# A change to a kernel

A Trainium2 kernel in Tile. Each change is traced through the code before it is run; then its result is given, and at the end why.

## The inputs

From the reference program:

~~~python
D_MODEL = 1024
BATCH = 1
SEQ = 512
DEPTH = 1
MEM_LEN = 256
RMS_EPS = 1e-6
SB_HEADS = 16
SB_HEAD_DIM = 64
SB_WIDTH = SB_HEADS * SB_HEAD_DIM
SB_BLOCK = 128
SSM_EXPAND = 2
SSM_INNER = SSM_EXPAND * D_MODEL
SSM_HEAD_DIM = 64
SSM_HEADS = SSM_INNER // SSM_HEAD_DIM
SSM_GROUPS = 4
SSM_STATE = 128
SSM_CONV = 4
SSM_CHUNK = 128
SSM_CONV_DIM = SSM_INNER + 2 * SSM_GROUPS * SSM_STATE
XA_HEADS = 4
XA_HEAD_DIM = D_MODEL // XA_HEADS
FFN_HIDDEN = ((8 * D_MODEL + 767) // 768) * 256
IN_SIZES = (SB_WIDTH, SB_WIDTH, SB_WIDTH, SSM_INNER, SSM_CONV_DIM, SSM_HEADS, D_MODEL, D_MODEL)
IN_WIDTH = 3 * SB_WIDTH + SSM_INNER + SSM_CONV_DIM + SSM_HEADS + 2 * D_MODEL
D_MIX = D_MODEL
ATT_HEADS = 8
ATT_KV_HEADS = 2
ATT_HEAD_DIM = 64
WINDOW = 128
ATT_BLOCK = 128
GLA_HEADS = 4
GLA_DK = 64
GLA_DV = 128
GLA_GATE_RANK = 16
GLA_TAU = 16.0
GLA_CHUNK = 64
PEER_HEADS = 8
PEER_QDIM = 256
N_KEYS = 128
N_EXPERTS = N_KEYS * N_KEYS
PEER_TOPK = 16
PEER_BLOCK = 128
NORM_EPS = 1e-6
def setup_inputs(seed=0):
    out = dict(first_inputs(seed))
    for name, value in second_inputs(seed + 1).items():
        if name != "x":
            out[name + "_2"] = value
    return out
def setup_inputs(seed=0):
    import zlib
    import numpy as np
    out = dict(_drawn_inputs(seed))
    spreads = {}
    factors = {'conv_b': 6.051,
     'g_ssm_norm': 4.271,
     'g_post_mix': 3.417,
     'g_pre_xa': 4.412,
     'g_mem': 2.973,
     'g_post_xa': 4.338,
     'g_pre_ffn': 4.05,
     'g_post_ffn': 5.765,
     'b_ada_2': 7.166,
     'norm1_w_2': 8.0,
     'attn_sinks_2': 35.856,
     'gla_gate_up_2': 2.737,
     'gla_gate_bias_2': 8.0,
     'gla_norm_w_2': 8.0,
     'norm2_w_2': 8.0,
     'peer_wq_2': 7.557,
     'peer_subkeys_2': 7.551,
     'peer_u_2': 8.0,
     'peer_v_2': 7.494,
     'final_norm_w_2': 7.352}
    for name, (base, spread) in spreads.items():
        noise = np.random.default_rng([zlib.crc32(name.encode()), seed]).standard_normal(out[name].shape)
        drawn = base * np.exp(spread * noise) if base else spread * noise
        out[name] = __import__('jax').numpy.asarray(drawn.astype(out[name].dtype))
    for name, factor in factors.items():
        out[name] = (out[name] * factor).astype(out[name].dtype)
    return out
~~~

## The kernel

This version passes the check below. Parts that the changes do not touch are left out, as marked.

~~~python
from contextlib import ExitStack
import numpy as np
import concourse.bass as bass
import concourse.tile as tile
from concourse import bacc, mybir
from concourse.bass_utils import run_bass_kernel_spmd
F32 = mybir.dt.float32
F32R = mybir.dt.float32r
BF = mybir.dt.bfloat16
I32 = mybir.dt.int32
U32 = mybir.dt.uint32
AF = mybir.ActivationFunctionType
OP = mybir.AluOpType
AX = mybir.AxisListType
PSUM = bass.MemoryType.PSUM
DRAM = bass.MemoryType.DRAM
S, D, T4 = 512, 1024, 4
EPS = 1e-6
NEG = -1e30
HID = 2816
NHID = HID // 128
TOPK = 16
NPK = 8
class Split:
    def __init__(self, hi, lo):
        self.hi, self.lo = hi, lo
    def __getitem__(self, idx):
        return Split(self.hi[idx], self.lo[idx])
class Kern:
    def __init__(self, tc, ctx, ins, out):
        self.tc, self.nc, self.I, self.out, self.pend, self.early = tc, tc.nc, ins, out, [], []
        pool = lambda **k: ctx.enter_context(tc.tile_pool(**k))
# ... lines 33 to 39 left out
        self.ident = self.cp.tile([128, 128], F32, name="ident")
        self.negh = self.cp.tile([128, 1], F32, name="negh")
        nc.vector.memset(self.negh, -0.5)
    def big(self, pool):
        return Split(pool.tile([128, 8, 512], F32R, name="hi"), pool.tile([128, 8, 512], F32R, name="lo"))
    def open_norm(self, ctx, bufs=2):
        self.rows = ctx.enter_context(self.tc.tile_pool(name="rows", bufs=bufs, reuse_waits="tile"))
    def sub(self, out, a, b):
        self.nc.vector.tensor_tensor(out, a, b, op=OP.subtract)
    def mul(self, out, a, b):
        self.nc.vector.tensor_tensor(out, a, b, op=OP.mult)
    def add(self, out, a, b):
        self.nc.vector.tensor_tensor(out, a, b, op=OP.add)
    def stt(self, out, a, s, b, op0, op1):
        return self.nc.vector.scalar_tensor_tensor(out, a, s, b, op0=op0, op1=op1)
    def act(self, out, in_, f, **k):
        return self.nc.scalar.activation(out, in_, f, **k)
    def psum(self):
        return self.pa.tile([128, 512], F32, name="pa")
    def gsum(self):
        return self.pg.tile([128, 512], F32, name="pg")
    def row_dma(self, t, src, n, eng=None):
        (eng or self.nc.gpsimd).dma_start(t, bass.AP(tensor=src.tensor, offset=src.offset, ap=[[0, 128], [1, n]]))
    def row(self, name, eng=None):
        t = self.rows.tile([128, D], F32, name="row")
        self.row_dma(t, self.I[name], D, eng)
        return t
    def split_to(self, dst, src, scale=None):
        if scale is None:
            self.hi_last = self.act(dst.hi, src, AF.Copy)
            return self.nc.vector.tensor_tensor(dst.lo, src, dst.hi.bitcast(F32), op=OP.subtract)
        else:
            self.act(dst.hi, src, AF.Copy, scale=scale)
            self.stt(dst.lo, src, scale, dst.hi.bitcast(F32), OP.mult, OP.subtract)
    def wload(self, src, n=1024):
        s = self.wp.tile([128, 1024], F32, name="ws", bufs=4)
        self.nc.sync.dma_start(s[:, :n], src)
        return s[:, :n]
    def wsplit(self, s, pool=None, lo_pool=False, dst=None):
        pool = pool or self.wp
        n = s.shape[-1]
        if dst is not None:
            w = Split(*(t.rearrange("p a b -> p (a b)") for t in (dst.hi, dst.lo)))
        else:
            w = Split(pool.tile([128, 1024], F32R, name="wh")[:, :n], pool.tile([128, 1024], F32R, name="wl")[:, :n])
        self.split_last = self.act(w.hi, s, AF.Copy)
        eng = self.nc.gpsimd if lo_pool else self.nc.vector
        eng.tensor_tensor(w.lo, s, w.hi.bitcast(F32), op=OP.subtract)
        return w
    def weight(self, src, n=1024, pool=None, lo_pool=False):
        return self.wsplit(self.wload(src, n), pool, lo_pool)
    def mm3(self, ps, a, b, first, last):
        mm = self.nc.tensor.matmul
        mm(ps, a.hi, b.hi, start=first, stop=False)
        mm(ps, a.hi, b.lo, start=False, stop=False)
        mm(ps, a.lo, b.hi, start=False, stop=last)
    def tmode(self, ps, w, hT, m=128, nk=8, first=True, last=True):
        for k in range(nk):
            self.mm3(ps, w[:, k * m:(k + 1) * m], hT[:, k, :], first and k == 0, last and k == nk - 1)
    def staggered(self, ws, hT):
        pss = [self.gsum() for _ in ws]
        for h in range(2):
            for i, w in enumerate(ws):
                self.tmode(pss[i][:, h * 256:h * 256 + 256], w, hT[:, :, h * 256:h * 256 + 256])
                if i in (0, 1 if h else len(ws) - 1):
                    self.flush()
        return pss
    def nmode(self, ps, ws, hT, tt, k0=0, first=True, last=True):
        n = 2 * len(ws)
        for k in range(n):
            w = ws[k // 2][:, (k % 2) * 512:(k % 2 + 1) * 512]
            self.mm3(ps, hT[:, k0 + k, tt * 128:(tt + 1) * 128], w, first and k == 0, last and k == n - 1)
    def rstd(self, parts, n, pool=None):
        nc = self.nc
        ss = self.sm.tile([128, 4], F32, name="ss", bufs=6)
        for i, p in enumerate(parts):
            junk = (pool or self.rows).tile([128, p.shape[-1]], BF, name="junk", bufs=1)
            self.sq_last = self.act(junk, p, AF.Square, accum_out=ss[:, i:i + 1])
        if len(parts) == 2:
            nc.gpsimd.tensor_tensor(ss[:, 0:1], ss[:, 0:1], ss[:, 1:2], op=OP.add)
        nc.gpsimd.tensor_scalar(ss[:, 2:3], ss[:, 0:1], 1.0 / n, EPS, op0=OP.mult, op1=OP.add)
        self.pow_last = nc.gpsimd.tensor_tensor(ss[:, 3:4], ss[:, 2:3], self.negh, op=OP.pow)
        return ss[:, 3:4]
    def transpose_split(self, src, dst, tt, k0=0, nk=8):
        for h in range(0, nk, 4):
            p = self.psum()
            for j in range(4):
                self.nc.tensor.transpose(p[:, j * 128:(j + 1) * 128], src[:, (h + j) * 128:(h + j + 1) * 128], self.ident)
            self.tr_last = self.split_to(dst[:, k0 + h:k0 + h + 4, tt * 128:(tt + 1) * 128], p.rearrange("p (k t) -> p k t", k=4))
    def norm_rows(self, x, row, shift=None, keep=None):
        r = self.rstd([x], D)
        h = keep if keep is not None else self.rows.tile([128, D], F32, name="hn", bufs=2)
        self.stt_last = self.stt(h, x, r, row, OP.mult, OP.mult)
        if shift is not None:
            self.add(h, h, shift)
        return h
    def norm_T(self, x, row, dst, tt, shift=None, keep=None, wait=False):
        self.pend.append((self.norm_rows(x, row, shift, keep), dst, tt))
        if not wait:
            self.flush()
    def flush(self):
        if self.pend:
            self.transpose_split(*self.pend.pop(0))
    def post_norm(self, pss, row, x):
        r = self.rstd(pss, D)
        for i, p in enumerate(pss):
            sl = slice(i * 512, (i + 1) * 512)
            self.stt(p, p, r, row[:, sl], OP.mult, OP.mult)
            self.add(x[:, sl], x[:, sl], p)
    def log1p(self, pool, e, out, shape, tag):
        nc = self.nc
        s = pool.tile(shape, F32, name=tag + "s", bufs=1)
        q = pool.tile(shape, F32, name=tag + "q", bufs=1)
# ... lines 153 to 161 left out
def stick_breaking(K, hT, oT, wv, fill):
    tc, nc, I = K.tc, K.nc, K.I
    with ExitStack() as st:
        p1 = st.enter_context(tc.tile_pool(name="sb1", bufs=1, reuse_waits="tile"))
        p2 = st.enter_context(tc.tile_pool(name="sb2", bufs=2, reuse_waits="tile"))
        mask = p1.tile([128, 512], F32, name="sbm")
        strict = p1.tile([128, 128], F32, name="strict")
# ... lines 169 to 171 left out
        v = p1.tile([128, T4, 1024], F32, name="v")
        kls = []
        for i in range(2):
            kls.append(p1.tile([128, 2, 512], F32R, name=f"kl{i}"))
            nc.gpsimd.memset(kls[i].bitcast(F32), 0.0)
        Pt = []
        for i in range(3):
            t = p1.tile([128, 513], F32, name=f"P{i}")
# ... lines 180 to 189 left out
        def project(hp, nm):
            ps = K.gsum()
            K.tmode(ps, K.weight(I["w_" + nm][hp]), hT)
            t = p2.tile([128, 2, 512], F32R, name=nm + "2")
# ... lines 194 to 204 left out
        def weights(h):
# ... lines 206 to 209 left out
            for tb in range(4):
# ... lines 211 to 216 left out
                be = p2.tile([128, n], F32, name=f"be{tb}", bufs=3)
                om = p2.tile([128, 512], F32, name="om")
                K.act(om[:, lo:], pz[:, lo:], AF.Sigmoid, scale=-0.125)
                K.act(be, pz[:, lo:], AF.Sigmoid, scale=0.125)
                P = Pt[cnt % 3]
# ... lines 222 to 228 left out
        def turn(h, rows, scs):
            for sc in scs:
                pt = K.psum()
                for tb in range(sc, 4):
                    nc.tensor.transpose(pt[:, tb * 128:(tb + 1) * 128], rows[tb][:, sc * 128:(sc + 1) * 128], K.ident)
                w = wT[h, sc] = p2.tile([128, 512 - sc * 128], F32, name=f"wT{sc}")
                if sc % 2:
                    nc.vector.tensor_copy(w, pt[:, sc * 128:])
                else:
                    K.act(w, pt[:, sc * 128:], AF.Copy)
        def values(hp):
            po = K.gsum()
            for sc in range(4):
                for j in range(2):
                    h = 2 * hp + j
                    nc.tensor.matmul(po[half[j], sc * 128:], v[:, sc, h * 64:h * 64 + 64], wT.pop((h, sc)), start=(sc == 0), stop=(sc == 3))
            K.split_to(oT[:, hp, :], po)
# ... lines 246 to 248 left out
        for h in range(18):
# ... lines 250 to 257 left out
            if 0 < h < 17:
                turn(h - 1, rows.pop(h - 1), (2, 3))
            if h < 16 and h % 2 == 0:
                fill(h // 2)
def ssd_steps(K, hT, p):
    tc, nc, I = K.tc, K.nc, K.I
    scr = K.dp.tile([32, 512], F32, name="scr_acs")
    scr2 = K.dp.tile([32, 4], F32, name="scr_cd")
    nat = p.tile([128, 4, 128], F32, name="nat")
    cd = p.tile([128, 32, 4], F32, name="cd")
    with tc.tile_pool(name="dtp", bufs=1, reuse_waits="tile") as pd:
        reset = pd.tile([32, 512], F32, name="reset")
        nc.gpsimd.dma_start(reset, I["reset"][:32])
        hv = pd.tile([32, 2], F32, name="hv")
        nc.gpsimd.dma_start(hv[:, 0:1], I["dt_bias"])
        nc.gpsimd.dma_start(hv[:, 1:2], I["a_log"])
        na = pd.tile([32, 1], F32, name="na")
# ... lines 275 to 279 left out
        xd = pd.tile([32, 512], F32, name="xd")
        ed = pd.tile([32, 512], F32, name="ed")
        stk = pd.tile([128, 512], F32, name="stk")
# ... lines 283 to 285 left out
        l1 = pd.tile([32, 512], F32, name="l1")
# ... lines 287 to 290 left out
        acs = pd.tile([32, 512], F32, name="acs")
# ... lines 292 to 308 left out
def ssd(K, hT, acc, steps, last, merge):
    scr, nat, cd = steps
    tc, nc, I = K.tc, K.nc, K.I
    with ExitStack() as st:
        p1 = st.enter_context(tc.tile_pool(name="sd1", bufs=1, reuse_waits="tile"))
        amask = p1.tile([128, 128], F32, name="amask")
        nc.gpsimd.dma_start(amask, I["ssd_mask"])
        cw = p1.tile([128, 24, 4], F32, name="cw")
        nc.gpsimd.dma_start(cw, I["conv_w"])
        cb = p1.tile([128, 24], F32, name="cb")
# ... lines 319 to 321 left out
        dskip = p1.tile([128, 32], F32, name="dskip")
        K.row_dma(dskip, I["d_skip"], 32)
        p2 = st.enter_context(tc.tile_pool(name="sd2", bufs=2, reuse_waits="tile"))
        def conv(w, f, out):
            ps = K.gsum()
            K.tmode(ps, w, hT)
            t = p2.tile([128, 512], F32, name="cv")
            K.act(t, ps, AF.Identity, scale=cw[:, f, 3:4], bias=cb[:, f:f + 1])
            for d in (1, 2, 3):
                K.stt(t[:, d:], ps[:, :512 - d], cw[:, f, 3 - d:4 - d], t[:, d:], OP.mult, OP.add)
            h = p2.tile([128, 512], F32, name="th")
            K.act(h, t, AF.Tanh)
            K.stt(out, h, 1.0, t, OP.add, OP.mult)
        def bc(ap, n):
            return ap[:, :, None].to_broadcast([128, ap.shape[1], n])
        v8 = lambda t: t.rearrange("p (e d) -> p e d", e=8)
        def front(g):
            d = {}
            d["BT"] = p2.tile([128, 512], F32, name="BT")
            d["CT"] = p2.tile([128, 512], F32, name="CT")
            d["xn"] = p2.tile([128, 4, 512], F32, name="xn")
            d["sz"] = p1.tile([128, 4, 512], F32, name="sz")
# ... lines 344 to 347 left out
            for i in range(4):
                xsT = p2.tile([128, 512], F32, name="xsT")
# ... lines 350 to 357 left out
            for tt in range(T4):
                ps = K.gsum()
                K.nmode(ps, ws, hT, tt)
                h = p2.tile([128, 512], F32, name="th")
# ... lines 362 to 364 left out
        def chunk(g, c, d, S0, yT, grow):
# ... lines 366 to 369 left out
            ab = p2.tile([128, 8, 128], F32, name="ab")
# ... lines 371 to 374 left out
            cbt = p2.tile([128, 256], F32, name="cbt")
            K.act(cbt[:, 128:], pc[:, 128:256], AF.Copy)
            K.mul(cbt[:, :128], pc[:, :128], amask)
            E = p2.tile([128, 8, 128], F32, name="E")
# ... lines 379 to 383 left out
            if c < 3:
                xw = p2.tile([128, 512], F32, name="xw", bufs=1)
# ... lines 386 to 388 left out
                S1 = p2.tile([128, 512], F32, name="St")
# ... lines 390 to 394 left out
            xc_ = p2.tile([128, 512], F32, name="xc")
# ... lines 396 to 399 left out
            if c > 0:
                pyo = K.psum()
                nc.tensor.matmul(pyo, CT[:, sl], S0, start=True, stop=True)
                ty = p2.tile([128, 512], F32, name="ty", bufs=1)
# ... lines 404 to 413 left out
        def branch(g, yT):
            ws = {}
            for m in range(8):
                ps = K.gsum()
                for i in range(m, min(8, m + 3)):
                    if i not in ws:
                        ws[i] = K.weight(I["w_br_ssm"][g, i], 512, lo_pool=g == 3)
                K.tmode(ps, ws.pop(m), yT, nk=4)
# ... lines 422 to 425 left out
                if g == 3:
                    for _ in range((0, 0, 0, 0, 0, 2, 1, 1)[m]):
                        K.early.append(K.weight(I["w_mix_out"][0, len(K.early)], lo_pool=True))
                    merge(m, p2)
        cur = front(0)
        d = next(cur)
        for _ in cur:
            pass
        for g in range(4):
# ... lines 435 to 437 left out
            yT = Split(p1.tile([128, 4, 512], F32R, name="yTh"), p1.tile([128, 4, 512], F32R, name="yTl"))
            grow = p2.tile([128, 512], F32, name="grow", bufs=1)
# ... lines 440 to 446 left out
def nmode_pairs(K, name, nk, hT, pool, done, loads=lambda dh: None):
    ws, begun, K.early = [], [K.early] if K.early else [], []
    for dh in range(2):
        ws.append(begun[dh] if dh < len(begun) else [K.weight(K.I[name][dh, k], pool=pool if k % 2 or begun else None) for k in range(nk // 2)])
        with K.tc.issue_after(K.split_last.ins):
            loads(dh)
    def part(tt, dh):
        ps = K.gsum()
        K.nmode(ps, ws[dh], hT, tt)
        return ps
    ahead = [part(tt, 0) for tt in range(2)]
    for tt in range(T4):
# ... lines 459 to 462 left out
def block1_mix(K, hT):
    tc, nc, I = K.tc, K.nc, K.I
    scr = K.dp.tile([8, 128, 2, 512], F32, name="scr_br")
    with ExitStack() as st:
        with tc.tile_pool(name="b1x", bufs=4, reuse_waits="tile") as px, ExitStack() as sn:
            K.open_norm(sn)
            xs, wv = [], []
            def load_x(tt):
                xs.append(px.tile([128, 1024], F32, name="xt"))
                nc.sync.dma_start(xs[tt], I["x"][tt * 128:(tt + 1) * 128, :])
# ... lines 473 to 475 left out
            for k in range(4):
                wv.append(K.wload(I["w_v"][0, k]))
                if k % 2:
                    load_x(1 + k // 2)
# ... lines 480 to 492 left out
        pst = st.enter_context(tc.tile_pool(name="b1s", bufs=1, reuse_waits="tile"))
        with tc.tile_pool(name="b1o", bufs=1, reuse_waits="tile") as po:
            oT = K.big(po)
            gates = {}
            def gate(m):
                pgt = K.gsum()
                K.tmode(pgt, K.weight(I["w_ga"][m]), hT)
                gates[m] = po.tile([128, 512], F32, name="gt", bufs=8)
                K.act(gates[m], pgt, AF.Tanh, scale=0.5)
            stick_breaking(K, hT, oT, wv, gate)
            steps = ssd_steps(K, hT, pst)
            for m in range(8):
                pb = K.gsum()
                K.tmode(pb, K.weight(I["w_br_att"][m]), oT)
                t = po.tile([128, 512], F32, name="am", bufs=2)
                K.stt(t, gates[m], 1.0, pb, OP.add, OP.mult)
                nc.scalar.dma_start(scr[m, :, 1], t)
        def last():
            yield
            for m in range(8):
                pgt = K.gsum()
                K.tmode(pgt, K.weight(I["w_gs"][m]), hT)
                t = pacc.tile([128, 512], F32, name="gs", bufs=1)
                K.act(t, pgt, AF.Tanh, scale=0.5)
                nc.sync.dma_start(scr[m, :, 0], t)
                if m % 2:
                    yield
        pacc = st.enter_context(tc.tile_pool(name="b1acc", bufs=1, reuse_waits="tile"))
        acc = pacc.tile([128, 8, 512], F32, name="acc")
        mT = K.big(K.pA)
        def merge(m, p):
            t = p.tile([128, 8, 128], F32, name="E" if m % 2 else "ab").rearrange("p (i a) b -> p i (a b)", i=2)
            nc.scalar.dma_start(t, scr[m])
            K.stt(acc[:, m, :], t[:, 0], 1.0, acc[:, m, :], OP.add, OP.mult)
            K.add(acc[:, m, :], acc[:, m, :], t[:, 1])
            K.split_to(mT[:, m, :], acc[:, m, :], scale=0.5)
        ssd(K, hT, acc, steps, last, merge)
    return mT
def mem_norm(K, p, room):
    mT = Split(p.tile([128, 8, 256], F32R, name="mmh"), p.tile([128, 8, 256], F32R, name="mml"))
    row = K.row("g_mem")
    for t in range(2):
        x = room[:, t, :]
        K.nc.scalar.dma_start(x, K.I["mem"][t * 128:(t + 1) * 128, :])
        K.norm_T(x, row, mT, t, keep=x, wait=True)
    return mT
def mem_kv(K, mT, kT, v):
    I = K.I
# ... lines 541 to 552 left out
def queries(K, p, hT):
    w = K.I["w_xq"]
    pss = K.staggered([K.weight(w[i]) for i in range(4)], hT)
    for h in range(4):
        q = Split(p.tile([128, 2, 512], F32R, name="xq"), K.rows.tile([128, 2, 512], F32R, name="hn", bufs=2))
        for j in range(2):
            if h < 2:
                ps = pss[2 * h + j]
            else:
                ps = K.gsum()
                K.tmode(ps, K.weight(w[2 * h + j]), hT)
            K.split_to(q[:, j, :], ps)
        yield q
def cross_attention(K, p, pp, first, qs, kT, v, oT):
    nc = K.nc
    for h in range(4):
        q = first[h]
        if 0 < h < 3:
            first.append(next(qs))
        if h == 3:
            K.early = [K.weight(K.I["w_xo"][0, k]) for k in range(4)]
        pT = Split(*(pp.tile([128, 2, 512], F32R, name="pT" + n) for n in "hl"))
        es = []
        for tt in range(T4):
# ... lines 577 to 581 left out
            s = p.tile([128, 4], F32, name="xs", bufs=4)
            nc.vector.tensor_reduce(s[:, 0:1], ps[:, :256], axis=AX.X, op=OP.max)
            nc.vector.tensor_scalar(s[:, 1:2], s[:, 0:1], -0.0625, None, op0=OP.mult)
            e = p.tile([128, 256], F32, name="xe", bufs=4)
            K.act(e, ps[:, :256], AF.Exp, scale=0.0625, bias=s[:, 1:2], accum_out=s[:, 2:3])
            nc.vector.reciprocal(s[:, 3:4], s[:, 2:3])
            nc.vector.tensor_scalar(e, e, s[:, 3:4], None, op0=OP.mult)
            es.append(e)
        for j in range(2):
            pt = K.psum()
# ... lines 592 to 599 left out
def swiglu(K, hT, side, last, done):
    tc, nc, I = K.tc, K.nc, K.I
    parts, k = [], 0
    for n in (6, 6, 5, 5):
        parts.append(list(range(k, k + n)))
        k += n
    with ExitStack() as st:
        wd = st.enter_context(tc.tile_pool(name="ffw", bufs=3, reuse_waits="tile"))
        act = K.big(K.pA)
        pa = st.enter_context(tc.tile_pool(name="ffa", bufs=1, reuse_waits="tile"))
        acc = pa.tile([128, T4, 1024], F32, name="facc")
        acts = {}
        def hidden(m, pss=None):
            if pss is None:
                pss = []
                for nm in ("w_gate", "w_up"):
                    pss.append(K.gsum())
                    K.tmode(pss[-1], K.weight(I[nm][m]), hT)
            pg_, pu = pss
            s = pa.tile([128, 512], F32, name="fs", bufs=2)
# ... lines 620 to 625 left out
        def down(i):
            ws = [K.weight(I["w_down"][m], pool=wd if n >= 3 else None) for n, m in enumerate(parts[i])]
            for tt in range(T4):
                pss = []
                for dh in range(2):
                    ps = K.psum()
                    cs = slice(dh * 512, (dh + 1) * 512)
                    for n, m in enumerate(parts[i]):
                        K.mm3(ps, acts[m][:, tt * 128:(tt + 1) * 128], ws[n][:, cs], n == 0, n == len(ws) - 1)
                    if i == 0:
                        K.act(acc[:, tt, cs], ps, AF.Copy)
                    else:
                        K.add(acc[:, tt, cs], acc[:, tt, cs], ps)
                if i == len(parts) - 1:
                    done(tt, [acc[:, tt, :]])
        first = K.staggered([K.weight(I[nm][m]) for m in range(2) for nm in ("w_gate", "w_up")], hT)
        for i, ms in enumerate(parts):
            for n, m in enumerate(ms):
                hidden(m, first[2 * m:2 * m + 2] if m < 2 else None)
                if n == 0 and i:
                    down(i - 1)
        last()
        down(len(parts) - 1)
def condition(K):
    K.silu_c = c = K.cp.tile([128, 3, 8], F32, name="c")
    one = K.cp.tile([128, 1], F32, name="one")
    K.nc.vector.memset(one, 1.0)
    K.ones = K.cp.tile([128, 1], F32R, name="ones")
    K.nc.vector.tensor_copy(K.ones, one)
    with K.tc.issue_after(K.hi_last.ins):
        K.nc.scalar.dma_start(c[:, 0, :], K.I["c"])
        K.act(c[:, 1, :], c[:, 0, :], AF.Silu)
def modulation(K):
    nc, I = K.nc, K.I
    K.scr_mod = scr = K.dp.tile([1, 6144], F32, name="scr_mod")
    c, ones = K.silu_c, K.ones
    hn = lambda: K.rows.tile([128, D], F32, name="hn", bufs=2)
# ... lines 663 to 687 left out
def mod_row(K, i, pool=None):
    t = (pool or K.rows).tile([128, D], F32, name="row")
    K.row_dma(t, K.scr_mod[0, i * D:(i + 1) * D], D, K.nc.scalar)
    return t
def gla_gates(K, q, hT, b):
    nc, I = K.nc, K.I
    reset = q.tile([128, 512], F32, name="reset")
    nc.gpsimd.dma_start(reset, I["reset"])
    gu = q.tile([16, 256], F32, name="gu")
    nc.gpsimd.dma_start(gu, I["gate_up"])
    gb = q.tile([128, 2], F32, name="gb")
# ... lines 699 to 701 left out
    lr = q.tile([16, 512], F32, name="lr")
    K.act(lr, ps[:16], AF.Copy)
    x = q.tile([128, 2, 512], F32, name="x")
# ... lines 705 to 708 left out
    e = q.tile([128, 2, 512], F32, name="e")
    K.act(e, x, AF.Abs)
    K.act(e, e, AF.Exp, scale=-1.0)
    l = q.tile([128, 2, 512], F32, name="l")
# ... lines 713 to 717 left out
def window_attention(K, q, pq, qT, kT, vT, mixT):
    nc, I = K.nc, K.I
    mask = q.tile([128, 256], F32, name="wm")
    nc.gpsimd.dma_start(mask, I["win_mask"])
    sink = q.tile([128, 8], F32, name="sink")
# ... lines 723 to 726 left out
    v = pq.tile([128, 512], F32, name="av").rearrange("p (c f) -> p c f", c=4)
    K.act(v, pt.rearrange("p (c f) -> p c f", c=4), AF.Copy)
    for n in range(4):
        lo = 0 if n else 128
        nk = 256 - lo
        sc = q.tile([128, 8, 256], F32, name="sc")
# ... lines 733 to 741 left out
        s = q.tile([128, 5, 8], F32, name="st", bufs=2)
# ... lines 743 to 759 left out
        for sb in range(lo // 128, 2):
            pTs = []
            for kv in range(2):
# ... lines 763 to 765 left out
                pTs.append(q.tile([128, 512], F32, name="pT", bufs=4))
# ... lines 767 to 771 left out
def gla_scores(K, A, lm, zp, b, gq, gk):
    nc = K.nc
    def scores(l, r, c, put, s=(0, 128), t=(0, 128)):
        ls, rs = (slice(c * 128 + u[0], c * 128 + u[1]) for u in (s, t))
        pss = [K.psum()[:, :256].rearrange("p (i t) -> p i t", i=2)[slice(*s), :, slice(*t)] for _ in range(2)]
        for i in range(2):
            for j, ps in enumerate(pss):
                hp = slice(j * 64, j * 64 + 64)
                nc.tensor.matmul(ps[:, i, :], l[hp, i, ls], r[hp, i, rs], start=True, stop=True)
        for j, ps in enumerate(pss):
            put(A[c].rearrange("p (i j) t -> p j i t", j=2)[slice(*s), j, :, slice(*t)], ps)
    def level(li):
        w = 64 >> li
        Z = zp.tile([128, 2, 512], F32, name="Z", bufs=3)
        bl = lambda t: t.rearrange("p i (n w) -> p (i n) w", w=2 * w)
        bv, zv = bl(b), bl(Z)
        ref = bv[:, :, w - 1:w].to_broadcast([128, 512 // w, w])
        nc.gpsimd.tensor_tensor(zv[:, :, :w], ref, bv[:, :, :w], op=OP.subtract)
        nc.gpsimd.tensor_tensor(zv[:, :, w:], bv[:, :, w:], ref, op=OP.subtract)
        K.act(Z, Z, AF.Exp)
        nc.gpsimd.tensor_tensor(zv[:, :, :w], zv[:, :, :w], bl(gk)[:, :, :w], op=OP.mult)
        nc.gpsimd.tensor_tensor(zv[:, :, w:], zv[:, :, w:], bl(gq)[:, :, w:], op=OP.mult)
        return Z
    for c in range(4):
        scores(gk, gq, c, lambda o, ps: K.mul(o, ps, K.ident[:, None, :].to_broadcast([128, 2, 128])))
    Z = level(0)
    yield
    for li in range(7):
# ... lines 800 to 806 left out
        Z = nxt
        yield
def gla_out(K, pw, pq, A, b, gq, gk, v, sg, mixT):
    nc = K.nc
    ke = pw.tile([128, 2, 512], F32, name="Z", bufs=3)
# ... lines 812 to 815 left out
    eb = pw.tile([128, 2, 512], F32, name="Z", bufs=3)
# ... lines 817 to 819 left out
    for c, n in ((0, 2), (2, 1)):
# ... lines 821 to 823 left out
        t = pq.tile([128, 512], F32, name="ak" if c else "aq3")
        K.act(t[:, :n * 256], pk[:, :n * 256], AF.Copy)
        kn += [t[:, i * 256:(i + 1) * 256] for i in range(n)]
    for c in range(3):
        St.append(pq.tile([128, 2, 2, 128], F32, name=f"aq{c}"))
# ... lines 829 to 839 left out
    for c in range(4):
# ... lines 841 to 849 left out
        sq = pw.tile([128, 4, 128], F32, name="pT", bufs=4)
        pv = po.rearrange("p (h e) -> p h e", h=4)
        K.act(sq, pv, AF.Square)
        s = pw.tile([128, 2, 4], F32, name="gs", bufs=2)
# ... lines 854 to 864 left out
def block2_mix(K, p, hT, gv, mixT):
    tc, nc, I = K.tc, K.nc, K.I
    with ExitStack() as st:
        b = p.tile([128, 2, 512], F32, name="b")
        gq = p.tile([128, 2, 512], F32, name="gq")
        gk = p.tile([128, 2, 512], F32, name="gk")
        A = [p.tile([128, 4, 128], F32, name=f"A{c}") for c in range(4)]
        lm = p.tile([128, 7, 128], I32, name="lm")
        nc.gpsimd.dma_start(lm, I["gla_masks"])
        gw = p.tile([128, 128], F32, name="gw")
        K.row_dma(gw, I["gla_norm_w"], 128)
        nc.vector.tensor_scalar(gw, gw, 0.5, None, op0=OP.mult)
        with ExitStack() as sw:
            pq = sw.enter_context(tc.tile_pool(name="wap", bufs=1, reuse_waits="tile"))
            def proj(w, out, scale=1.0):
                ps = K.gsum()
                K.tmode(ps, K.weight(w), hT)
                K.act(out, ps, AF.Copy, scale=scale)
                return out
            aq = lambda n: pq.tile([128, 512], F32, name=n)
            with tc.tile_pool(name="glp", bufs=1, reuse_waits="tile") as pg_:
# ... lines 886 to 892 left out
            pw = sw.enter_context(tc.tile_pool(name="wsc", bufs=1, reuse_waits="tile"))
# ... lines 894 to 896 left out
            def gates(tt):
                ps = K.gsum()
                K.nmode(ps, ws, hT, tt)
                if tt % 2 == 0:
                    room.append(K.wp.tile([128, 1024], F32, name="ws", bufs=4).rearrange("p (c h e) -> p c h e", c=2, h=4))
                t = room[-1][:, tt % 2]
                ps = ps.rearrange("p (h e) -> p h e", h=4)
                K.act(t, ps, AF.Tanh, scale=0.5)
                K.stt(t, t, 1.0, ps, OP.add, OP.mult)
                K.mul(t, t, gw[:, None, :].to_broadcast([128, 4, 128]))
                sg.append(t)
            sc = gla_scores(K, A, lm, pw, b, gq, gk)
            out = gla_out(K, pw, pq, A, b, gq, gk, gv, sg, mixT)
# ... lines 910 to 919 left out
            for c in range(4):
                next(out)
                pss.append(K.gsum())
                K.nmode(pss[c], ws[c % 2], mixT, c // 2, last=False)
            ws[0].append(K.weight(I["w_out"][0, 2]))
            next(out)
    return ws, pss
NTOK = 384
TB = 32
GR = 5
NST = 84
PS = 2.5
SS = 1.54
GA = 3.0
RA = 0.7
EA = 18
MIX = "AADA"
GB = 0.95
LAST = 2
NE = 128
def top16(K, sc, tv, ti):
    nc = K.nc
    nc.vector.max(tv[:, 0:8], sc)
    nc.vector.max_index(ti[:, 0:8], tv[:, 0:8], sc)
    nc.vector.match_replace(sc, tv[:, 0:8], sc, -3e38)
    nc.vector.max(tv[:, 8:16], sc)
    nc.vector.max_index(ti[:, 8:16], tv[:, 8:16], sc)
class Peer:
    def __init__(self, K, x, hT, h3):
        self.K, self.x, self.hT, self.h3, self.gt, self.left, self.us, self.sels, self.sT = K, x, hT, h3, {}, None, {}, {}, {}
    def queries(self, p):
        K, nc, I = self.K, self.K.nc, self.K.I
        sk = p.tile([128, 16, 128], F32, name="sk", bufs=1)
        nc.scalar.dma_start(sk, I["subkeys"])
        first = K.staggered([K.weight(I["w_pq"][f]) for f in range(4)], self.hT)
        for f in range(16):
            if f < 4:
                ps = first[f]
            else:
                ps = K.gsum()
                K.tmode(ps, K.weight(I["w_pq"][f]), self.hT)
            q = p.tile([128, 512], F32, name="pq")
            K.act(q, ps, AF.Copy)
            pz = K.psum()
            for tt in range(T4):
                nc.tensor.matmul(pz[:, tt * 128:(tt + 1) * 128], q[:, tt * 128:(tt + 1) * 128], sk[:, f, :], start=True, stop=True)
            sc = p.tile([128, T4, 128], F32, name="psc")
            K.act(sc, pz.rearrange("p (t n) -> p t n", t=4), AF.Copy)
            for tt in range(T4):
                top16(K, sc[:, tt, :], self.tv[:, tt, f, :], self.ti[:, tt, f, :])
    def gates(self, w, tt):
        K, nc = self.K, self.K.nc
        tv, ti, io = self.tv, self.ti, self.io
        cand = w.tile([128, 8, 128], F32, name="oh")[:, :, :80]
# ... lines 974 to 978 left out
        bv = w.tile([128, 8, TOPK], F32, name="bv")
        bp = w.tile([128, 8, TOPK], U32, name="bp")
        tif = w.tile([128, 16, TOPK], F32, name="tif")
# ... lines 982 to 986 left out
        pos = w.tile([128, 4, 8, TOPK], U32, name="pos")
# ... lines 988 to 997 left out
        sel = w.tile([128, 3, 128], F32, name="sel", bufs=2)
        for z in range(2):
            t = tif.rearrange("p (h z) k -> p z h k", z=2)[:, z, :, None, :]
            T = w.tile([128, 8, 128], F32, name="oh").rearrange("p h (k j) -> p h k j", j=8)
            K.act(T, t[:, :, :, 0:8].to_broadcast([128, 8, TOPK, 8]), AF.Copy)
            yield
            for i, n in ((3, 8), (2, 4), (1, 2), (0, 1)):
                bits = w.tile([128, 8, TOPK], U32, name="bits", bufs=2)
# ... lines 1006 to 1014 left out
        s = w.tile([128, 2, 8], F32, name="gsum")
# ... lines 1016 to 1020 left out
    def choose(self, w):
        K, nc = self.K, self.K.nc
        yield from self.gates(w, 3)
        sel = self.sels.pop(3)
        f = w.tile([128, 4, 128], F32, name="pos")
        K.stt(f[:, 0, :], sel[:, 0, :], 128.0, sel[:, 1, :], OP.mult, OP.add)
        K.stt(f[:, 1, :], sel[:, 1, :], 128.0, sel[:, 0, :], OP.mult, OP.add)
        nc.vector.tensor_copy(self.idx, f[:, 0:2, :])
        nc.vector.tensor_copy(self.g3, sel[:, 2, :])
        self.known = True
        yield
        for tt in range(3):
            yield from self.gates(w, tt)
    def turn(self, w, tt):
        K = self.K
        pt = K.psum()
        for i in range(3):
            K.nc.tensor.transpose(pt[:, i * 128:(i + 1) * 128], self.sels[tt][:, i, :], K.ident)
        self.sT[tt] = w.tile([128, 3, 128], F32, name="sT", bufs=2)
        K.act(self.sT[tt], pt[:, :384].rearrange("p (i t) -> p i t", i=3), AF.Copy)
    def matrix(self, w, n):
        K, nc = self.K, self.K.nc
        tt, t0 = divmod(4 * n, 128)
        sT, cs = self.sT[tt], range(t0, t0 + 4)
        o1 = w.tile([128, 4, 128], F32, name="o1", bufs=4)
        o2 = w.tile([128, 4, 128], F32, name="o2", bufs=4)
        if MIX[n % len(MIX)] == "A":
            for t, c in enumerate(cs):
                K.act(o1[:, t, :], self.io, AF.Abs, bias=sT[:, 0, c:c + 1], scale=-1.0)
            K.act(o1, o1, AF.Relu, scale=-1.0, bias=1.0)
        else:
            nc.vector.tensor_tensor(o1, self.io[:, None, :].to_broadcast([128, 4, 128]), sT[:, 0, t0:t0 + 4][:, :, None].to_broadcast([128, 4, 128]), op=OP.is_equal)
        for t, c in enumerate(cs):
            nc.vector.tensor_scalar(o2[:, t, :], self.io, sT[:, 1, c:c + 1], sT[:, 2, c:c + 1], op0=OP.is_equal, op1=OP.mult)
        yield
        ps = K.psum().rearrange("p (n t) -> p n t", t=4)
# ... lines 1057 to 1060 left out
        if t0 == 0:
            self.G = K.pA.tile([128, 128, TB], F32, name="G", tag="lo" if block % 2 else "hi")
# ... lines 1063 to 1066 left out
    def gather(self, p):
        K, nc, I = self.K, self.K.nc, self.K.I
        rows = []
        def load():
            z, k = divmod(len(rows), 128)
            if z < 2:
                r = p.tile([128, D], F32, name="gr", bufs=GR)
                table = I["u_rows"] if z == 0 else I["peer_v"].rearrange("b a d -> (b a) d")
                nc.gpsimd.indirect_dma_start(out=r, out_offset=None, in_=table, in_offset=bass.IndirectOffsetOnAxis(ap=self.idx[:, z, k:k + 1], axis=0))
                rows.append(r)
            elif len(rows) < 258:
                rows.append(p.tile([128, D], F32, name="gr", bufs=GR))
                K.row_dma(rows[-1], I["final_norm_w"] if len(rows) > 257 else K.scr_mod[0, 5 * D:6 * D], D, nc.sync)
        for _ in range(4):
            load()
# ... lines 1082 to 1085 left out
        hid = p.tile([128, 128], F32, name="hid3", bufs=1)
# ... lines 1087 to 1098 left out
    def load_u(self, e):
        if e < NE and e not in self.us:
            self.us[e] = self.K.wload(self.K.I["peer_u"][e])
    def split_u(self, e):
        if e < NE and not isinstance(self.us[e], Split):
            self.us[e] = self.K.wsplit(self.us[e])
    def up(self, e):
        ps = self.K.gsum()
        self.K.tmode(ps[:, :NTOK], self.us.pop(e), self.hT[:, :, :NTOK])
        return ps
    def active(self, p, ps):
        t = p.tile([128, NTOK], F32, name="hid", bufs=4)
        self.K.act(t, ps[:, :NTOK], AF.Gelu)
        return t
    def gates_in(self, p, e):
        g = e // 4
        if g not in self.gt:
            self.gt[g] = p.tile([128, NTOK // TB, 4, TB], F32, name="gt", bufs=2)
            self.K.nc.sync.dma_start(self.gt[g], self.scr_g[:, :, 4 * g:4 * g + 4, :].rearrange("c p b t -> p c b t"))
    def gate(self, p, e, t):
        K = self.K
        v = lambda a: a.rearrange("p (c t) -> p c t", t=TB)
        K.mul(v(t), v(t), self.gt[e // 4][:, :, e % 4, :])
        a = Split(p.tile([128, NTOK], F32R, name="ah", bufs=6), p.tile([128, NTOK], F32R, name="al", bufs=6))
        K.split_to(a, t)
        return a
    def down(self, es, hs, vs, first=False, last=False):
        for tt in range(3):
            for dh in range(2):
                for i in range(len(es)):
                    self.K.mm3(self.acc[tt][dh], hs[i][:, tt * 128:(tt + 1) * 128], vs[i][:, dh * 512:(dh + 1) * 512], first and i == 0, last and i == len(es) - 1)
            if last:
                self.finish(tt, self.acc[tt])
    def finish(self, tt, parts, y=None):
        K = self.K
        y = self.pe.tile([128, D], F32, name="gr", bufs=GR) if y is None else y
        n = D // len(parts)
        for i, a in enumerate(parts):
            sl = slice(i * n, (i + 1) * n)
            K.mul(y[:, sl], a, self.grow[:, sl])
            K.add(y[:, sl], y[:, sl], self.x[:, tt, sl])
        r = K.rstd([y], D, self.pe)
        self.store()
        self.left = tt, y, r
    def store(self):
        if self.left:
            tt, y, r = self.left
            self.K.stt(y, y, r, self.frow, OP.mult, OP.mult)
            self.K.nc.sync.dma_start(self.K.out[tt * 128:(tt + 1) * 128, :], y)
    def run(self):
        K, x = self.K, self.x
        tc, nc, I = K.tc, K.nc, K.I
        scr_h = K.dp.tile([NST, 128, NTOK], F32, name="scr_h")
        self.scr_g = K.dp.tile([NTOK // TB, 128, 128, TB], F32, name="scr_g")
        with ExitStack() as st:
            pk = st.enter_context(tc.tile_pool(name="pek", bufs=1, reuse_waits="tile"))
            self.io = pk.tile([128, 128], F32, name="io")
            nc.scalar.dma_start(self.io, I["iota"])
            self.acc3 = pk.tile([128, D], F32, name="acc3")
            self.idx = pk.tile([128, 2, 128], I32, name="idx")
            self.g3 = pk.tile([128, 128], F32, name="g3")
            self.dot = pk.tile([128, 128], F32, name="dot")
            pu = st.enter_context(tc.tile_pool(name="peu", bufs=3, reuse_waits="tile"))
            self.pe = pg_ = st.enter_context(tc.tile_pool(name="peg", bufs=1, reuse_waits="tile"))
            gat, done, self.known, early = self.gather(pg_), 0, False, 0
            with ExitStack() as sg:
                pt = sg.enter_context(tc.tile_pool(name="pet", bufs=1, reuse_waits="tile"))
                self.tv = pt.tile([128, T4, 16, TOPK], F32, name="tv")
                self.ti = pt.tile([128, T4, 16, TOPK], U32, name="ti")
                with tc.tile_pool(name="peq", bufs=2, reuse_waits="tile") as p:
                    self.queries(p)
                w = sg.enter_context(tc.tile_pool(name="gtw", bufs=1, reuse_waits="tile"))
                choice, ready, steps, owed = self.choose(w), [], [], 0.0
                for e in range(4):
                    self.load_u(e)
                    if e < 2:
                        self.split_u(e)
                made, ps, old = 0, None, []
                with tc.manual_schedule():
                    for e in range(NST):
# ... lines 1179 to 1182 left out
                        self.split_u(e + 2)
                        for m in old:
                            next(m)
                        now, steps, old = steps, [], steps
                        tt = made // 32
                        if made < 96 and tt in self.sT:
                            owed = min(owed + SS, 96 - made)
                            while owed >= 1 and made // 32 in self.sT:
                                steps.append(self.matrix(w, made))
                                next(steps[-1])
                                made += 1
                                owed -= 1
                        for tt in self.sels:
                            if tt not in self.sT:
                                self.turn(w, tt)
                        early += RA * (self.known and e >= EA)
                        while done < int(early):
                            next(gat)
                            done += 1
                        ready.append(e)
                        for _ in range(int(len(ready) * PS) - int((len(ready) - 1) * PS) if not self.sT else 1):
                            next(choice, None)
                        ps = self.up(e)
                        for m in now:
                            next(m)
                    t = self.active(pu, ps)
                    nc.sync.dma_start(scr_h[NST - 1], t)
                assert made == 96 and not steps and not old, (made, len(steps), len(old), len(ready))
            pv = st.enter_context(tc.tile_pool(name="pev", bufs=3, reuse_waits="tile"))
            ring = K.big(K.pA)
            self.acc = [[K.psum(), K.psum()], [K.psum(), K.psum()], [K.gsum(), K.gsum()]]
            jobs = list(range(NST, NE)) + list(range(NST))
            nup, n = NE - NST, NE
            with tc.manual_schedule():
                loads, downs = {}, []
                def load(i):
                    if i < n:
                        e = jobs[i]
                        if i < nup:
                            self.load_u(e)
                        else:
                            loads[e, "h"] = pu.tile([128, NTOK], F32, name="hid", bufs=4)
                            nc.sync.dma_start(loads[e, "h"], scr_h[e])
                        if i > 1:
                            self.gates_in(pv, e)
                def load_v(i):
                    if i < n and (jobs[i], "v") not in loads:
                        loads[jobs[i], "v"] = K.wload(I["peer_v"][jobs[i]])
                def split_u(i):
                    if i < nup:
                        self.split_u(jobs[i])
# ... lines 1234 to 1240 left out
                for i, e in enumerate(jobs):
# ... lines 1242 to 1246 left out
                    t = self.active(pu, self.up(e)) if i < nup else loads[e, "h"]
                    want = early + (i + 1) * GA if i < nup else early + nup * GA + (i + 1 - nup) * GB
                    while done < min(257, int(want)):
                        next(gat, None)
                        done += 1
                    v = K.wsplit(loads[e, "v"], dst=ring[:, i % 4 * 2:i % 4 * 2 + 2, :] if i < nup else None)
                    h = self.gate(pv, e, t)
                    if downs and i < n - LAST:
                        self.down(*downs.pop(), first=i == 1)
                    if downs:
                        for a, b in zip(downs[0], ([e], [h], [v])):
                            a += b
                    else:
                        downs.append(([e], [h], [v]))
                for _ in gat:
                    pass
                self.down(*downs[0], last=True)
                self.store()
def build(tc, ins, out):
    with ExitStack() as ctx:
        K = Kern(tc, ctx, ins, out)
        nc, I = K.nc, K.I
        K.pA = ctx.enter_context(tc.tile_pool(name="bufA", bufs=1, side="right"))
        mT = block1_mix(K, K.big(K.pA))
        xp = ctx.enter_context(tc.tile_pool(name="xres", bufs=1, side="right", reuse_waits="tile"))
        x = xp.tile([128, T4, 1024], F32, name="x")
        K.pB = ctx.enter_context(tc.tile_pool(name="bufB", bufs=1, reuse_waits="tile"))
        with ExitStack() as sn:
            K.open_norm(sn)
            with ExitStack() as sl, ExitStack() as sr:
                pm = sr.enter_context(tc.tile_pool(name="memT", bufs=1, side="right", reuse_waits="tile"))
                hT = K.big(K.pB)
                rows = []
                def loads(dh):
                    rows.append(K.row("g_pre_xa" if dh else "g_post_mix", eng=nc.scalar))
                    for tt in (2 * dh, 2 * dh + 1):
                        nc.scalar.dma_start(x[:, tt, :], I["x"][tt * 128:(tt + 1) * 128, :])
                def done(tt, pss):
                    K.post_norm(pss, rows[0], x[:, tt, :])
                    K.norm_T(x[:, tt, :], rows[1], hT, tt, wait=True)
                with tc.tile_pool(name="b1w", bufs=4, reuse_waits="tile") as wp2:
                    nmode_pairs(K, "w_mix_out", 8, mT, wp2, done, loads)
                p = sl.enter_context(tc.tile_pool(name="xap", bufs=2, reuse_waits="tile"))
                qs = queries(K, p, hT)
                pkv = sl.enter_context(tc.tile_pool(name="kv", bufs=1, reuse_waits="tile"))
                mmT = mem_norm(K, pm, pkv.tile([128, 2, 1024], F32, name="kT"))
                first = [next(qs), next(qs)]
                kT = pkv.tile([128, 8, 256], F32R, name="kT")
                kT = [Split(kT[:, 4 * i:4 * i + 4], K.rows.tile([128, 4, 256], F32R, name="row")) for i in range(2)]
                v = Split(*(pkv.tile([128, 2, 1024], F32R, name="v" + n) for n in "hl"))
# ... lines 1297 to 1299 left out
                pp = sl.enter_context(tc.tile_pool(name="xpt", bufs=2, side="right", reuse_waits="tile"))
# ... lines 1301 to 1305 left out
                def done(tt, pss):
                    K.post_norm(pss, rows2[0], x[:, tt, :])
                    K.norm_T(x[:, tt, :], rows2[1], hT2, tt, wait=True)
                with tc.tile_pool(name="xaw", bufs=4, reuse_waits="tile") as wp2:
                    nmode_pairs(K, "w_xo", 8, oT, wp2, done)
            row4 = K.row("g_post_ffn")
            def done(tt, parts):
                r = K.rstd(parts, D)
                K.stt(parts[0], parts[0], r, row4, OP.mult, OP.mult)
                K.add(x[:, tt, :], x[:, tt, :], parts[0])
                K.norm_T(x[:, tt, :], nxt[1], nxt[0], tt, shift=nxt[2], keep=parts[0], wait=True)
                if tt > 1:
                    K.flush()
            pr = sn.enter_context(tc.tile_pool(name="row3", bufs=1, reuse_waits="tile"))
# ... lines 1320 to 1322 left out
        with tc.tile_pool(name="b2p", bufs=1, reuse_waits="tile") as p:
            gv = p.tile([128, T4, 512], F32, name="gv")
# ... lines 1325 to 1333 left out
        with ExitStack() as sn:
# ... lines 1335 to 1337 left out
            h3 = ctx.enter_context(tc.tile_pool(name="h3", bufs=1, side="right", reuse_waits="tile")).tile([128, D], F32, name="h3")
            def add(tt, pss):
                for i, ps in enumerate(pss):
                    sl = slice(i * 512, (i + 1) * 512)
                    K.mul(ps, ps, gate[:, sl])
                    K.add(x[:, tt, sl], x[:, tt, sl], ps)
                K.norm_T(x[:, tt, :], scale, hT, tt, shift=shift, keep=h3 if tt == 3 else None, wait=True)
            with tc.tile_pool(name="b2w", bufs=4, reuse_waits="tile") as wp2:
                for dh in range(2):
                    ws[dh] += [K.weight(I["w_out"][dh, k], pool=wp2) for k in range(len(ws[dh]), 4)]
                for tt in range(T4):
                    pss = begun[2 * tt:2 * tt + 2] or [K.gsum() for _ in range(2)]
                    for dh in range(2):
                        k0 = 4 if tt < 2 else 0
                        K.nmode(pss[dh], ws[dh][k0 // 2:], mixT, tt, k0=k0, first=tt > 1)
                        if dh == 0 and tt > 1:
                            K.flush()
                    add(tt, pss)
        Peer(K, x, hT, h3).run()
def _tpan(w):
    k, n = w.shape
    return w.reshape(k // 128, 128, n // 128, 128).transpose(2, 1, 0, 3).reshape(n // 128, 128, k)
def _npan(w):
    k, n = w.shape
    return w.reshape(k // 256, 2, 128, n // 512, 512).transpose(3, 0, 2, 1, 4).reshape(n // 512, k // 256, 128, 1024)
def consts():
# ... lines 1364 to 1372 left out
    for li in range(7):
        w = 64 >> li
        s, t = i[:, None], i[None, :]
        ms.append((s // (2 * w) == t // (2 * w)) & (s % (2 * w) < w) & (t % (2 * w) >= w))
    c["gla_masks"] = np.stack(ms, 1).astype(np.int32)
    return c
# ... lines 1379 to 1426 left out
def kernel(**inputs):
    arrays = layout(inputs)
    nc = bacc.Bacc("TRN2", target_bir_lowering=False, num_devices=1, dynamic_dma_scratch_size=2048)
    ins, feed = {}, {}
    for n, v in arrays.items():
        feed[f"in_{n}"] = v
        ins[n] = nc.dram_tensor(f"in_{n}", v.shape, mybir.dt.from_np(v.dtype), kind="ExternalInput").ap()
    out = nc.dram_tensor("out", (S, D), F32, kind="ExternalOutput").ap()
    with tile.TileContext(nc) as tc:
        build(tc, ins, out)
    r = run_bass_kernel_spmd(nc, [feed], core_ids=[0])
    return r.results[0]["out"].reshape(1, S, D)
~~~

## The check

Each version is built for the chip and then run in the instruction-level simulator with its race detector on. The run must end, and the outputs must be finite and agree with the reference within bounds. A version can fail by a data race, a semaphore race, a deadlock, NaN or inf, wrong values, a read of memory that it has not written, or a refusal by the build. The simulator fills memory that was never written with NaN and refuses most reads of bytes that still belong to an earlier tile. Tile gives a tile its slot at its first write; tiles of one tag take their slots in the order in which the code first writes them, while other ready work may be reordered; a deadlock over slots is found when the kernel is built.

## Change 1, to the kernel above

~~~diff
--- before.py
+++ after.py
@@ -927,14 +927,15 @@
 NTOK = 384
 TB = 32
 GR = 5
-NST = 84
+NST = 81
 PS = 2.5
+PM = 0.85
 SS = 1.54
 GA = 3.0
-RA = 0.7
-EA = 18
+RA = 0.9
+EA = 30
 MIX = "AADA"
-GB = 0.95
+GB = 0.9
 LAST = 2
 NE = 128
 def top16(K, sc, tv, ti):
@@ -1168,7 +1169,7 @@
                 with tc.tile_pool(name="peq", bufs=2, reuse_waits="tile") as p:
                     self.queries(p)
                 w = sg.enter_context(tc.tile_pool(name="gtw", bufs=1, reuse_waits="tile"))
-                choice, ready, steps, owed = self.choose(w), [], [], 0.0
+                choice, ready, steps, owed = self.choose(w), 0.0, [], 0.0
                 for e in range(4):
                     self.load_u(e)
                     if e < 2:
@@ -1193,21 +1194,22 @@
                                 made += 1
                                 owed -= 1
                         for tt in self.sels:
-                            if tt not in self.sT:
+                            if tt not in self.sT and tt < 3:
                                 self.turn(w, tt)
                         early += RA * (self.known and e >= EA)
                         while done < int(early):
                             next(gat)
                             done += 1
-                        ready.append(e)
-                        for _ in range(int(len(ready) * PS) - int((len(ready) - 1) * PS) if not self.sT else 1):
+                        ready += PM if self.sT else PS
+                        while ready >= 1:
                             next(choice, None)
+                            ready -= 1
                         ps = self.up(e)
                         for m in now:
                             next(m)
                     t = self.active(pu, ps)
                     nc.sync.dma_start(scr_h[NST - 1], t)
-                assert made == 96 and not steps and not old, (made, len(steps), len(old), len(ready))
+                assert made == 96 and not steps and not old, (made, len(steps), len(old))
             pv = st.enter_context(tc.tile_pool(name="pev", bufs=3, reuse_waits="tile"))
             ring = K.big(K.pA)
             self.acc = [[K.psum(), K.psum()], [K.psum(), K.psum()], [K.gsum(), K.gsum()]]
~~~

### Trace

1. The diff in order.
- `NST` 84 to 81: trips of the first loop, `scr_h` planes, `jobs`, `nup`, and the mapping of `jobs` onto gate groups `e // 4` (tag "gt", bufs=2).
- `PM = 0.85` is new. `RA`, `EA` and `GB` change the number of `next(gat)` calls per trip (tag "gr").
- `ready` becomes a float.
- `turn` gains `tt < 3` (tag "sT", one `K.psum()`).
- `choice` is paced by `PM` once `self.sT` is filled.
- The assert message loses `len(ready)`; its condition stays.

2. Names. `ready` starts at 0.0. The removed `ready.append(e)` and the removed `len(ready)` in the assert were its printed list uses. `PM` is a module constant. The range 1179-1182 is left out, so a use of `ready` there cannot be seen; no printed line leaves a list use. This closes on the printed text.

3. Pacing of `choice`. Before `sT` exists, `ready` runs 2.5 (two steps, 0.5 left), then 3.0 (three steps). The old expression gave int(2.5)-0=2, then 5-2=3. After `sT` exists there are 0.85 steps a trip instead of 1: the first trip may give none or one, according to the remainder. `next(choice, None)` tolerates an exhausted generator. Slower choice makes `self.sels[1]` and `[2]` later, and the 96 matrices must end within 81 trips. At 1.54 a trip, 96 matrices need at least 63 trips. The number of yields in `gates` is partly left out, so the assert cannot be evaluated. This stays open but unsupported as a fault.

4. `tt < 3`. `choose` does `yield from self.gates(w, 3)` and then `self.sels.pop(3)`. Were `gates` to yield between setting `sels[3]` and ending, the old loop could turn block 3, which has no matrices (`NTOK = 384`). The guard only excludes that. Blocks 0, 1 and 2 still pass through `turn`, and `matrix` reads only `self.sT[tt]` with tt = 4n // 128, at most 2. Closed.

5. Gather counts. With `known` set before trip 30, `early` grows over trips 30 to 80: 51 * 0.9 = 45.9. Phase two adds 47 * 3.0 = 141, then 81 * 0.9 = 72.9, total 259.8, capped by `min(257, int(want))`. The old sum was 66 * 0.7 + 44 * 3 + 84 * 0.95 = 258. The final `for _ in gat` drains the rest. If `known` came later, more steps would simply be left to that drain. `self.idx` is written before `self.known = True`. Closed.

6. `scr_h` has 81 planes; the printed tail stores plane 80. Phase two reads planes 0 to 80 through `loads[e, "h"]`. Experts 81 to 127 are computed by `up`. Counts: 47 + 81 = 128, so every expert occurs once. The store at e - 1 inside the loop lies in left-out lines, and no printed constant ties it to 84. Indices closed.

7. U tiles across the phases. `load_u` and `split_u` test membership and type, so an expert already loaded or split is not repeated. Prefetched experts 81, 82 and so on are exactly the first jobs. `ring` uses planes `i % 4 * 2` for i < 47, within 8. `down(first=i == 1)` starts the accumulators at i = 1, before later groups. The multiple-of-four property matters to none of these.

8. Gate groups, by hand. Old order: e = 84..127 gives g = 21..31, then e = 0..83 gives g = 0..20. Each group is one contiguous run of four jobs, and two slots rotate. New order: e = 81, 82, 83 gives g = 20; 84..127 gives 21..31; 0..79 gives 0..19; the last job, e = 80, gives g = 20 again.

9. Is group 20 loaded again for e = 80? The guard is `if g not in self.gt`, and no printed line removes an entry. So `gates_in` at i = 127 does nothing, and `gate` reads `self.gt[20]`, the tile of jobs 0 to 2. The data themselves would be right: `scr_g[:, :, 80:84, :]` includes expert 80. The question is the slot.

10. A tile's release depends on all its accessors. The last reader of `gt[20]` is the multiply of job 127, so that tile keeps one of the two "gt" slots through all of phase two. `gt[21]` takes the other. `gt[22]` then needs `gt[21]` released, which follows the gate of e = 87 (i = 6). The first reader of `gt[22]` is e = 88 (i = 7).

11. Does one rotating slot suffice? `load(i)` issues `gates_in` for job i. Its call sites (1234-1240, 1242-1246) are left out, but it is a prefetch: `load(2)` likely precedes job 0's gate. With a lookahead of two or more, the write of `gt[22]` stands in the code before the gates of jobs 5 and 6, whose finish it now needs. Formerly it needed only `gt[20]`, whose four readers already stood earlier.

12. The region is under `tc.manual_schedule()`, so reordering that would move the load behind later loads on sync is not expected. If slots are handed out in written order, the load waits for a release from instructions that come after it. If only each engine's own order is kept, sync stops at this `dma_start`. The loads behind it include later U panels and V panels (`wload`, also on sync). Vector must run `wsplit` of a job's V panel, and splits of later U panels, before the gate that would release the slot. Where such a load sits behind the blocked one, sync waits on vector and vector on sync. The exact offsets are unseen; a short lookahead with V loaded far enough ahead would escape.

13. Could wrong data result instead? Only if the slot were given away while `gt[20]` still has a reader. The release rule prevents that, so F and G rank below a slot cycle.

14. Weighing. The chief finding is `gt[20]`, alive from the second phase's start to its last job because 81 is not a multiple of 4, leaving one slot for a prefetched two-slot rotation in fixed order. It is first met at `gt[22]`, and a slot deadlock found at build is the likely result. The `made == 96` assert is the next risk, unresolved. The forecast is a deadlock, with doubt from the unprinted load offsets.

Verdict before the run: it deadlocks (chance of passing: 23 in 100).

### Result

The version deadlocked.

~~~text
DeadlockException: Deadlock detected!
Tile gt_22120 (needed by I-22121, InstDMACopy from kernel.py::1118) is waiting for a slot of tag 'gt' (without tag= or offset=, a tile's tag is its name) of pool 'pev' (bufs=2); all of that tag's slots are held by gt_18740, gt_21818.
Tile gr_22306 (needed by I-22309, InstDMACopy from kernel.py::1076) is waiting for a slot of tag 'gr' (without tag= or offset=, a tile's tag is its name) of pool 'peg' (bufs=5); all of that tag's slots are held by gr_22163, gr_22226, gr_22231, gr_22236, gr_22270.
If the tiles on a line above must be live at the same time, raise bufs= for their tag or give some of them another tag.
  line 1437, in kernel: with tile.TileContext(nc) as tc:
~~~

## Trying a fix

Steps 9 and 10 found it: `gt_18740`, likely group 20, stays in `self.gt` for expert 80 and holds one of two "gt" slots while `gt_22120` waits; `gr_22306` likely stalls behind it. The entry must be dropped after expert 83's gate, so that expert 80 loads afresh.

~~~diff
--- before.py
+++ after.py
@@ -1121,4 +1121,6 @@
         v = lambda a: a.rearrange("p (c t) -> p c t", t=TB)
         K.mul(v(t), v(t), self.gt[e // 4][:, :, e % 4, :])
+        if e % 4 == 3:
+            del self.gt[e // 4]
         a = Split(p.tile([128, NTOK], F32R, name="ah", bufs=6), p.tile([128, NTOK], F32R, name="al", bufs=6))
         K.split_to(a, t)
~~~

Jobs 0 to 2 use the first group 20 tile, which is then free to release; job 127 finds no entry and loads a second one. All other groups are runs of four ending at `e % 4 == 3`, so no later gate misses its key, and two slots rotate again at the old offsets from `nup`. The remaining risk is that the waiting "gr" tile has a cause of its own in the changed gather pace, which seems the smaller one. Chance of passing: 83 in 100.

The patched version passed the check.

The run confirms, in the build and the simulator, that dropping the entry cures the fault: the first tile of group 20 can be released after expert 83's gate, and the "gr" wait is gone with it. It shows neither which group each named tile was nor the rest of the cycle. All of the change is kept. Only a second load of group 20, for expert 80, is added, and no order beyond what that tile's slot needs.

## Why change 1 failed

A slot is freed only after all accessors of its tile. The message does not give this rule; it says only which tiles hold the slots. A cached tile with one far-off reader therefore takes its slot out of the rotation for as long as that reader is outstanding. Before the change `NST = 84`, divisible by 4, protected these lines: each group was one contiguous run, and group 20 ended with the last job.

On a chip. The build stops while the instructions are being ordered, so no program exists and nothing reaches a chip.

The trace in hindsight. Steps 8 to 10 decided it. Step 14 places the stall too early: "It is first met at `gt[22]`". The ids do not fit: 3078 between the two holders against 302 to the waiter makes the second holder likely group 31 and the waiter group 0, so one slot served several groups first. Steps 11 and 12 rested on left-out call sites of `load`; their chain through the U and V panels on sync is not confirmed, and the message names "gr" instead. Step 11 is also wrong in "Formerly it needed only `gt[20]`": by the old order of step 8, group 20 came last, and group 22, the second group, took a free slot. The build had reached the end of `tile.TileContext`, so the doubt of step 3 about `assert made == 96` is settled: it held. Step 2 leaves out a printed list use of `ready`: the removed `range(int(len(ready) * PS) - int((len(ready) - 1) * PS) ...)` also took its length; its conclusion stands. The patched version keeps `NST`, `PM`, `RA`, `EA` and `GB` as changed and passes, so none of them needed to be undone.

To carry over. When a split point of a job order changes, check that it still falls on a boundary of the groups that share a cached tile; otherwise one group is used at both ends and, unless its entry is dropped and loaded again, holds a slot of its tag in between.
